# A change to a kernel

A Trainium2 kernel in raw Bass for eight cores. Each change is traced through the code before it is run; then its result is given, and at the end why.

## The inputs

From the reference program:

~~~python
D_MODEL = 2048
BATCH = 4
SEQ = 2048
DEPTH = 1
DEC_BATCH = 128
DEC_SEQ = 8
D_MIX = 2 * D_MODEL
GATE_WIDTH = D_MIX // 2
GATE_HEADS = 16
GATE_HEAD_DIM = GATE_WIDTH // GATE_HEADS
CHUNK = 128
SSM_WIDTH = D_MIX - GATE_WIDTH
SSM_HEAD_DIM = 64
SSM_HEADS = SSM_WIDTH // SSM_HEAD_DIM
SSM_GROUPS = 4
SSM_STATE = 128
SSM_CONV = 4
SSM_CHUNK = 128
SSM_CONV_DIM = SSM_WIDTH + 2 * SSM_GROUPS * SSM_STATE
IN_DIM = 2 * GATE_WIDTH + SSM_WIDTH + SSM_CONV_DIM + SSM_HEADS
D_FF = 11 * D_MODEL // 4
FFN_CONV = 3
EPS = 1e-6
def setup_inputs(seed: int = 0) -> dict:
    key = jax.random.key(seed)
    ks = jax.random.split(key, 32)
    nrm = jax.random.normal
    f32 = jnp.float32
    dt0 = jnp.exp(jax.random.uniform(ks[12], (DEPTH, SSM_HEADS), f32, np.log(1e-3), np.log(1e-1)))
    return {
        "x_prompt": nrm(ks[0], (BATCH, SEQ, D_MODEL), f32),
        "x_sample": nrm(ks[1], (DEC_BATCH, DEC_SEQ, D_MODEL), f32),
        "state_ssm": 0.1 * nrm(ks[2], (DEPTH, DEC_BATCH, SSM_HEADS, SSM_HEAD_DIM, SSM_STATE), f32),
        "state_ssm_conv": nrm(ks[3], (DEPTH, DEC_BATCH, SSM_CONV - 1, SSM_CONV_DIM), f32),
        "state_ffn_conv": nrm(ks[4], (DEPTH, DEC_BATCH, FFN_CONV - 1, 2 * D_FF), f32),
        "norm_mix_pre": 1.0 + 0.1 * nrm(ks[5], (DEPTH, D_MODEL), f32),
        "w_in": nrm(ks[6], (DEPTH, D_MODEL, IN_DIM), f32) * D_MODEL ** -0.5,
        "gate_ln_g": 1.0 + 0.1 * nrm(ks[7], (DEPTH, GATE_WIDTH), f32),
        "gate_ln_b": 0.01 * nrm(ks[8], (DEPTH, GATE_WIDTH), f32),
        "gate_w_s": nrm(ks[9], (DEPTH, GATE_HEADS, CHUNK, CHUNK), f32) * CHUNK ** -0.5,
        "gate_b_s": 1.0 + 0.1 * nrm(ks[10], (DEPTH, GATE_HEADS, CHUNK), f32),
        "ssm_conv_w": nrm(ks[11], (DEPTH, SSM_CONV, SSM_CONV_DIM), f32) * SSM_CONV ** -0.5,
        "ssm_conv_b": 0.01 * nrm(ks[13], (DEPTH, SSM_CONV_DIM), f32),
        "ssm_dt_bias": dt0 + jnp.log(-jnp.expm1(-dt0)),
        "ssm_a_log": jnp.log(jax.random.uniform(ks[14], (DEPTH, SSM_HEADS), f32, 1.0, 16.0)),
        "ssm_d": 1.0 + 0.1 * nrm(ks[15], (DEPTH, SSM_HEADS), f32),
        "ssm_norm_w": 1.0 + 0.1 * nrm(ks[16], (DEPTH, SSM_WIDTH), f32),
        "w_out": nrm(ks[17], (DEPTH, D_MIX, D_MODEL), f32) * D_MIX ** -0.5,
        "norm_mix_post": 1.0 + 0.1 * nrm(ks[18], (DEPTH, D_MODEL), f32),
        "norm_ffn_pre": 1.0 + 0.1 * nrm(ks[19], (DEPTH, D_MODEL), f32),
        "ffn_w_up": nrm(ks[20], (DEPTH, D_MODEL, 2 * D_FF), f32) * D_MODEL ** -0.5,
        "ffn_conv_w": nrm(ks[21], (DEPTH, FFN_CONV, 2 * D_FF), f32) * FFN_CONV ** -0.5,
        "ffn_conv_b": 0.01 * nrm(ks[22], (DEPTH, 2 * D_FF), f32),
        "ffn_w_down": nrm(ks[23], (DEPTH, D_FF, D_MODEL), f32) * D_FF ** -0.5,
        "norm_ffn_post": 1.0 + 0.1 * nrm(ks[24], (DEPTH, D_MODEL), f32),
    }
~~~

## The kernel

This version passes the check below. Parts that the changes do not touch are left out, as marked.

~~~python
import contextlib
import numpy as np
import concourse.bass as bass
import concourse.mybir as mybir
from concourse.bass_utils import run_bass_kernel_spmd
F32 = mybir.dt.float32
BF16 = mybir.dt.bfloat16
AF = mybir.ActivationFunctionType
ALU = mybir.AluOpType
D = 2048
DFF = 5632
EPS = 1e-6
NEG = -30000.0
NSLOT = 4
ADD, SUB, MUL, MAX, POW = ALU.add, ALU.subtract, ALU.mult, ALU.max, ALU.pow
# ... lines 16 to 32 left out
SSDT = {"A": 4, "B": 5}
# ... lines 34 to 42 left out
    def ev(self, *key):
        self.n += 1
        self.at[key] = self.n
        return 1
    def dma(self, *key):
        self.n += 16
        self.at[key] = self.n
        return 16
    def of(self, *key):
        return self.at[key] if self.strict else self.at.get(key, 1)
# ... lines 53 to 70 left out
def emit(nc, tables, strict):
    din = {}
    def inp(name, shape):
        din[name] = nc.dram_tensor(name, list(shape), F32, kind="ExternalInput").ap()
        return din[name]
    def outp(name, shape):
        return nc.dram_tensor(name, list(shape), F32, kind="ExternalOutput").ap()
    xl_d = inp("xl", [4, 128, 16 * 256])
# ... lines 79 to 85 stand in the diff
    inp("w_in", [36, 128, 4096])
    inp("w_v", [8, 128, 4096])
    wdt_d = inp("w_dt", [128, 512])
# ... lines 89 to 102 stand in the diff
    o_fconv_p = outp("o_fconv_p", [128, 88, 2])
# ... lines 104 to 111 left out
    def alloc(stack, name, shape, dt=F32):
        uid[0] += 1
        return stack.enter_context(nc.sbuf_tensor("t%d_%s" % (uid[0], name), list(shape), dt))
    def sb(name, shape, dt=F32):
# ... lines 116 to 122 stand in the diff
    selc = sb("selc", [128, 32], BF16)
    nsel = sb("nsel", [128, 32], BF16)
    selj = sb("selj", [128, 16])
# ... lines 126 to 140 stand in the diff
    nmp, nfp, lng, lnb, snw, dpair, nmo, nfo = (vec[:, i, :] for i in range(8))
    dtb, alog = (h32[:, i, :] for i in range(2))
    def place(at, name, shape, dt=F32):
        with contextlib.ExitStack() as st:
            if at > 0:
                alloc(st, "pad", [128, int(at * 512)], BF16)
            return alloc(st, name, shape, dt)
    def fit(gaps, *tiles):
        free = [list(x) for x in gaps]
        out = {}
        for (name, shape, dt) in tiles:
            n = 1
            for s in shape[1:]:
                n *= s
            kb = (n * (4 if dt is F32 else 2) + 63) // 64 / 16.0
            for f in free:
                if f[1] - f[0] >= kb:
                    out[name] = place(f[0], name, shape, dt)
                    f[0] += kb
                    break
            else:
                raise ValueError("no room for %s of %.2f KB in %s" % (name, kb, free))
        return out
    END = 164.75
    St = place(0, "St", [128, 2048])
    Sb = place(8, "Sb", [128, 2048], BF16)
    sm = {g: place(at, "sm", [128, 4, 5, 32]) for g, at in (("L1", 12), ("L2", 14.5), ("A", 12), ("B", 14.5))}
    dtr = place(17, "dtr", [128, 2, 5, 32])
    csT = place(18.25, "csT", [128, 5, 128], BF16)
    xdt7 = place(19.5, "xdt7", [128, 2048], BF16)
    BT7 = place(23.5, "BT7", [128, 4, 128], BF16)
    cstage = place(57, "cstage", [128, 4, 128])
# ... lines 173 to 176 left out
    h7 = place(137.25, "h7", [128, 16, 128], BF16)
# ... lines 178 to 183 stand in the diff
    xdl = [place(68 + i, "xdl", [128, 4, 128], BF16) for i in range(3)]
# ... lines 185 to 187 left out
    Q46 = place(71, "Q46", [128, 512])
    Q7 = place(162.75, "Q7", [128, 512])
# ... lines 190 to 192 left out
    BT = {"A": place(73.25, "BT", [128, 4, 514], BF16), "B": place(109, "BT", [128, 4, 640], BF16)}
    CT = {"A": place(77.5, "CT", [128, 4, 514], BF16), "B": place(114, "CT", [128, 4, 640], BF16)}
# ... lines 195 to 197 left out
    cst = {"A": [place(84.5, "cstr", [128, 640]), place(87, "cstm", [128, 640], BF16)],
           "B": [place(43, "cstr", [128, 640]), place(45.5, "cstm", [128, 640], BF16)]}
    sconv = place(141.5, "sconv", [128, 24, 48])
    gv = {"A": place(89, "gv", [128, 5, 2048], BF16), "B": place(141.5, "gv", [128, 5, 2048], BF16)}
    raw = {"A": place(109, "raw", [128, 5, 512]), "B": place(40.5, "raw", [128, 5, 512])}
# ... lines 203 to 206 left out
    SCR = [("xdtp0", [128, 8, 128], BF16), ("xdtp1", [128, 8, 128], BF16), ("Ep0", [128, 512], F32),
           ("Ep1", [128, 512], F32), ("ysA0", [128, 512], F32), ("ysA1", [128, 512], F32), ("sq0", [128, 512], F32)]
# ... lines 209 to 219 stand in the diff
    Ej = place(162.75, "Ej", [128, 16, 32])
    daj = place(147, "daj", [128, 16, 32])
    GT = {"A": fit([(148, 160), (57, 81.5)], ("wst", [128, 2048], F32), ("Q", [128, 16, 128], F32),
# ... lines 223 to 234 left out
    CH = {"A": {"sq": [place(19.5, "sqw", [128, 512]), place(21.5, "sqw", [128, 512])], "acc": place(12, "accw", [128, 512]),
# ... lines 236 to 245 left out
    FI = {"A": {"sq": [place(141 + 2 * i, "sqf", [128, 510]) for i in range(2)], "acc": place(145, "accf", [128, 510]),
# ... lines 247 to 254 left out
    const_in = sig("const_in")
    x_in = [[sig("x_in%d_%d" % (i, p)) for p in range(4)] for i in range(2)]
# ... lines 257 to 269 left out
    sx = sig("small_mm_done")
    ae = sig("act_evac")
    aq = sig("act_step")
    de = sig("dve_evac")
    dq = sig("dve_step")
    po = sig("pool_step")
# ... lines 276 to 296 left out
    def pe_wdone(count=1):
        for j in range(wcur[0] - count, wcur[0]):
            wfree[j] = mm.n
# ... lines 300 to 305 left out
    def pe_bank(pe, nb, *freed):
        b = ring["n"] % nb
        ring["n"] += 1
        if b in ring["free"]:
            s, key = ring["free"][b]
            pe.wait_ge(s.h, s.of(*key))
        ring["free"][b] = (freed[0], freed[1:])
        bank_of[freed[1:]] = b
        return ps[:, b, :]
# ... lines 315 to 324 left out
    def pe_norm(pe, g, p):
        w = PIECES[g][p][1]
        pe.wait_ge(dq.h, dq.of("nacc", g, p))
# ... lines 328 to 334 stand in the diff
            return (g, p - 1)
        b = {"L2": "L1", "A": "L2", "B": "A"}[g]
        return (b, len(PIECES[b]) - 1)
# ... lines 338 to 401 left out
        src = xsl[u % 3]
        dst = bf(ps[:, 6, 0:256])
# ... lines 404 to 476 left out
    def pe_halo(pe):
# ... lines 478 to 484 left out
            pe.matmul(ps[:, 3, 64 + 2 * gq:66 + 2 * gq], BT7[:, gq, :], CT["A"][:, gq, 0:2])
        for b in range(16):
            o = pe.matmul(ps[:, 3, 72 + 2 * b:74 + 2 * b], selp["A"][:, b, :], csT[:, 4, 126:128])
        o.then_inc(sx.h, sx.ev("seg7"))
        pe.wait_ge(po.h, po.of("Sb7", 3))
        for b in range(16):
            o = pe.matmul(ps[:, 4, 2 * b:2 * b + 2], Sb[:, b * 128:(b + 1) * 128], CT["A"][:, b // 4, 0:2])
        o.then_inc(sx.h, sx.ev("yo7"))
        pe.wait_ge(dq.h, dq.of("Lh7"))
# ... lines 494 to 504 left out
    def pe_vunit(pe, g, b, i, Wa, Wb):
        if g == "A":
# ... lines 507 to 513 stand in the diff
        o.then_inc(mm.h, mm.ev("v", g, b, i))
    def pe_ssd(pe, g):
        m = M[g]
        nstep = 4 * SSDT[g]
        pe.wait_ge(dq.h, dq.of("csT", g))
# ... lines 519 to 537 left out
        def front(s):
# ... lines 539 to 562 left out
            if kd == "p":
# ... lines 564 to 569 left out
                for b in range(4):
                    h = 8 * q + 2 * b
                    o = pe.matmul(ps[:, 6, b * 128:(b + 1) * 128], selp[g][:, h // 2, :], csT[:, i, :])
# ... lines 573 to 586 stand in the diff
                pe.wait_ge(de.h, de.of("D", g, s - 1))
            for b in range(4):
                for e in range(2):
                    hh = 2 * b + e
# ... lines 591 to 596 stand in the diff
                    pe.wait_ge(ae.h, ae.of("Ep", g, s + 1))
                elif g == "B":
                    pe.wait_ge(ae.h, ae.of("cb", g, 4))
                else:
                    pe.wait_ge(de.h, de.of("Stadd", g, 14))
                pe.matmul(ps[:, 6, :], m["Bt%d" % (i % 2)][:, q * 128:(q + 1) * 128], m["xdtd%d" % (s % 2)][:, :]
                          ).then_inc(sx.h, sx.ev("st", g, s))
        def mean(s):
# ... lines 605 to 615 stand in the diff
            vt = min(i, 3) if s < 16 else None
            if s < nstep:
                if q == 0:
                    if i < 4:
                        Wa = pe_w(pe)
# ... lines 621 to 635 stand in the diff
        pe.wait_ge(de.h, de.of("Stadd", g, 15))
        pe.wait_ge(aq.h, aq.of("ln", "rst", g, 15))
# ... lines 638 to 703 left out
        yo = ps[:, 3, 0:64]
# ... lines 705 to 811 left out
    XT = {("B", 0): xstB[0], ("B", 1): xstB[1], ("B", 2): xstB[0]}
    for _g in ("L1", "L2", "A"):
        for _p in range(2):
            XT[_g, _p] = xst[_p]
# ... lines 816 to 832 stand in the diff
# ... lines 833 to 835 left out
    def ln_exp(a):
        table(a, "natural_log_exp_and_others")
    def act_rs(a, out, parts, eps, *key):
        ln_exp(a)
        for c0, n, src in parts:
            o = a.activation(out[:, c0:c0 + n], src, AF.Ln, bias=eps)
        o.then_inc(aq.h, aq.ev("ln", *key))
        a.wait_ge(aq.h, aq.n)
        a.activation(out, out, AF.Exp, scale=-0.5).then_inc(aq.h, aq.ev(*key))
    def act_nrs(a, g, p):
        w = PIECES[g][p][1]
        a.wait_ge(sx.h, sx.of("nmean", g, p))
        if (g, p) != ("L1", 0):
            a.wait_ge(dq.h, dq.of("hT", *norm_before(g, p)))
        ln_exp(a)
        act_rs(a, nrs[:, 0:w], [(0, w, ps[:, 4, 0:w])], EPS, "nrs", g, p)
    def act_chain_rs(a, g, which):
        a.wait_ge(sx.h, sx.of("mean", which, g))
        dst = CH[g]["acc"] if (which, g) == ("x", "A") else (FI[g]["rs"] if which == "f" else CH[g]["rs"])
# ... lines 855 to 868 left out
        a.activation(e1, e1, AF.Exp, scale=-1.0).then_inc(aq.h, aq.ev())
# ... lines 870 to 897 left out
    def act_silu(a, g, u):
# ... lines 899 to 901 left out
        src = cacc[u % 3]
# ... lines 903 to 917 left out
        else:
            dst = BT[g] if c < 20 else CT[g]
# ... lines 920 to 922 left out
    def act_Stl(a, g, u):
        c = ORD[g][u]
        if c >= 16:
            return
        a.wait_ge(sx.h, sx.of("Stl", g, c))
        if g == "L1":
            a.copy(St[:, c * 128:(c + 1) * 128], ps[:, 7, 0:128]).then_inc(aq.h, aq.ev("Stl", g, c))
            return
        if c >= 4 and c % 4 == 0:
            a.wait_ge(po.h, po.of("St7", c // 4 - 1))
        k = (c % 4) * 128
        a.copy(Q46[:, k:k + 128], ps[:, 7, 0:128])
        a.copy(Q7[:, k:k + 128], ps[:, 7, 128:256]).then_inc(aq.h, aq.ev("Stl", g, c))
# ... lines 936 to 941 stand in the diff
            if u == 3:
# ... lines 943 to 950 stand in the diff
                act_nrs(a, nxt, 0)
# ... lines 952 to 989 left out
    def act_ssd(a, g):
        m = M[g]
        nstep = 4 * SSDT[g]
# ... lines 993 to 1005 left out
        def sq(s):
            a.wait_ge(po.h, po.of("ysz", g, s))
            if s:
                a.wait_ge(sx.h, sx.of("mean", g, s - 1))
            a.activation(m["sq0"][:, :], m["ysA%d" % (s % 2)][:, :], AF.Square).then_inc(aq.h, aq.ev("sq", g, s))
        def gelus(b):
# ... lines 1012 to 1034 stand in the diff
                    if i >= 2 and i < 4:
                        a.wait_ge(sx.h, sx.of("st", g, 4 * i - 5))
                    bt = BtS if i == 4 else m["Bt%d" % (i % 2)]
                    a.copy(bt[:, :], bf(ps[:, 2, 0:256])).then_inc(ae.h, ae.ev("Bt", g, i))
# ... lines 1039 to 1053 left out
                if i < 4:
                    a.wait_ge(sx.h, sx.of("Rp", g, s))
                    if s >= 2:
# ... lines 1057 to 1070 stand in the diff
        if g == "B":
            for q in range(4):
                a.wait_ge(sx.h, sx.of("RpS", q))
                if q == 0:
                    a.wait_ge(de.h, de.of("D", g, 19))
# ... lines 1076 to 1156 left out
        dst = ch["sq"][f % 2] if f else ch["acc"]
# ... lines 1158 to 1180 left out
    def act_down(a, g):
# ... lines 1182 to 1186 left out
        for f in range(16):
            for ck, (c0, n) in enumerate(DCH[g]):
                a.wait_ge(mm.h, mm.of("fo", g, f, ck))
                bk = pb("fo", g, f, ck)[:, 0:n]
# ... lines 1191 to 1193 left out
                dst = fi["sq"][f % 2] if f else fi["acc"]
# ... lines 1195 to 1211 stand in the diff
                act_xmain(a, g)
# ... lines 1213 to 1227 left out
    def h64(v, n=8):
        return v.rearrange("p (h q) -> p h q", q=64)
    def per_head(v, n):
        return mk(v, [(1, n), (0, 64)])
    def dve_nadd(v, g, p, k):
        w = PIECES[g][p][1]
# ... lines 1234 to 1240 stand in the diff
    def dve_nout(v, g, p, k0, k1):
        c0, w = PIECES[g][p]
        if k0 == 0:
            v.wait_ge(aq.h, aq.of("nrs", g, p))
        for k in range(k0, k1):
            o = v.scalar_tensor_tensor(H[g][:, k, c0:c0 + w], XT[g, p][:, k, 0:w], nmp[:, k:k + 1], nrs[:, 0:w], MUL, MUL)
        if k1 == 16:
            o.then_inc(dq.h, dq.ev("hT", g, p))
# ... lines 1249 to 1275 left out
        bk = psf[:, region["tap", g, c]:region["tap", g, c] + lead + npr + (128 if s else 0)]
# ... lines 1277 to 1343 left out
        src = ps[:, 6:8, :].rearrange("p a b -> p (a b)")[:, 0:640]
# ... lines 1345 to 1357 left out
        v.tensor_copy(d[64:96, :], r[64:96, :]).then_inc(dq.h, dq.ev("csT", g))
# ... lines 1359 to 1387 left out
        v.tensor_tensor(t[:, :, :], xs["A"][:, :, 0:2], mk(dpair, [(1, 16), (0, 2)]), MUL).then_inc(dq.h, dq.ev())
# ... lines 1389 to 1395 left out
        v.tensor_tensor(y[:, :, :], y[:, :, :], mix["A"][:, 16:32, 0:2], MUL).then_inc(dq.h, dq.ev())
# ... lines 1397 to 1401 left out
        v.tensor_tensor(mix["A"][:, 16:32, 0:2].rearrange("p (g b) t -> p g b t", g=4),
                        y[:, :, :].rearrange("p (g b) t -> p g b t", g=4),
                        mk(m7["rs"][:, 0, :], [(2, 4), (0, 4), (1, 2)]), MUL).then_inc(dq.h, dq.ev("halo"))
    def dve_ssd(v, g):
        m = M[g]
        nstep = 4 * SSDT[g]
# ... lines 1408 to 1415 left out
        def front(s):
# ... lines 1417 to 1433 left out
            if i < 4:
                ep = m["Ep%d" % (s % 2)]
                v.wait_ge(sx.h, sx.of("yo", g, s))
                v.wait_ge(ae.h, ae.of("Ep", g, s))
                v.tensor_tensor(ep[:, :], ps[:, 7, :], ep[:, :], MUL).then_inc(de.h, de.ev("yo", g, s))
        def vraw(b, i):
            v.wait_ge(mm.h, mm.of("v", g, b, i))
# ... lines 1441 to 1447 stand in the diff
            y = m["ysS"][:, q, :] if i == 4 else m["ysA%d" % (s % 2)]
            if i < 4 and s >= 2:
                v.wait_ge(dq.h, dq.of("yout", g, s - 2))
            for b in range(4):
                f = 4 * q + b
# ... lines 1453 to 1458 stand in the diff
                d = St[:, q * 512:(q + 1) * 512]
                v.tensor_tensor(d, d, ps[:, 6, :], ADD).then_inc(de.h, de.ev("Stadd", g, s))
        def out(s):
            i, q = s // 4, s % 4
            v.wait_ge(aq.h, aq.of("rst", g, s))
# ... lines 1464 to 1469 left out
        for s in range(nstep + 3):
# ... lines 1471 to 1501 stand in the diff
            for r in range(2):
                v.wait_ge(ws_in[0].h, ws_in[0].of(g))
                v.tensor_tensor(t["wsTp"][:, 8 * r:8 * r + 8, :], mk(t["wst"][:, r * 1024:(r + 1) * 1024], [(128, 8), (1, 128)]),
                                mk(Umat["p"], [(0, 8), (1, 128)]), MUL).then_inc(dq.h, dq.ev("wsl", g, r))
# ... lines 1506 to 1517 left out
            v.tensor_copy(mix["B"][:, :, 0:2], mixt[:, :, :]).then_inc(dq.h, dq.ev("mixcp"))
# ... lines 1519 to 1569 left out
            v.tensor_copy(mixt[:, :, :], mix["A"][:, :, 512:514]).then_inc(dq.h, dq.ev())
# ... lines 1571 to 1579 left out
                o = v.scalar_tensor_tensor(mix[g][:, 16 + f, 514:642], M["B"]["ysS"][:, q, b * 128:(b + 1) * 128],
                                           snw[:, f:f + 1], t["EpS"][:, q, 0:128], MUL, MUL)
# ... lines 1582 to 1588 left out
            v.tensor_tensor(a[:, :], a[:, :], CH[g]["sq"][f % 2][:, :], ADD).then_inc(dq.h, dq.ev("accw", g, f))
# ... lines 1590 to 1597 left out
            pl.tensor_tensor(a[:, :], a[:, :], CH["A"]["sq"][f % 2][:, :], ADD).then_inc(po.h, po.ev("accx", f))
# ... lines 1599 to 1604 left out
            v.tensor_tensor(a[:, :], a[:, :], CH[g]["sq"][f % 2][:, :], ADD).then_inc(dq.h, dq.ev("accx", g, f))
# ... lines 1606 to 1616 left out
        v.scalar_tensor_tensor(h2["A"][:, f, :], x1A[f % 4][:, :], nfp[:, f:f + 1], CH["A"]["acc"][:, :], MUL, MUL
                               ).then_inc(dq.h, dq.ev("h2", "A", f))
# ... lines 1619 to 1621 left out
            v.tensor_copy(h2["B"][:, :, 0:2], h2["A"][:, :, 510:512])
        v.scalar_tensor_tensor(h2["B"][:, f, 2:644], mo["B"][:, f, :], nfp[:, f:f + 1], CH["B"]["rs"][:, :], MUL, MUL
                               ).then_inc(dq.h, dq.ev("h2", "B", f))
# ... lines 1625 to 1702 left out
                v.tensor_tensor(a[:, :], a[:, :], FI[g]["sq"][f % 2][:, :], ADD).then_inc(dq.h, dq.ev("accf", g, f))
# ... lines 1704 to 1709 left out
    def dve_final(v):
        for f in range(16):
            dve_yn(v, "B", f)
            if f % 2 == 0:
                v.wait_ge(xr_in[f % 6].h, xr_in[f % 6].of("y", "B", f))
# ... lines 1715 to 1726 stand in the diff
        v.tensor_copy(Mnb["s"][:, :], cstage[:, 2, :])
        v.tensor_copy(selc[:, :], cstage[:, 3, 0:32])
# ... lines 1729 to 1744 stand in the diff
# ... lines 1745 to 1761 left out
    def pool_load(pl, count=1):
        for _ in range(count):
            j = wnext[0]
            if j == len(WORD):
                return
            if j >= NSLOT:
                pl.wait_ge(mm.h, wfree.get(j - NSLOT, 1))
            w, idx, n = WORD[j]
            pl.dma_start(out=wslot[j % NSLOT][:, 0:n], in_=din[w][idx, :, :]
                         ).then_inc(wload[j % NSLOT].h, wload[j % NSLOT].dma(j))
            wnext[0] += 1
    def pool_conv(pl, g, u):
# ... lines 1774 to 1776 left out
        pl.wait_ge(de.h, de.of("tap", g, c))
        pl.tensor_tensor(cacc[u % 3][:, o:npr], cacc[u % 3][:, o:npr], caccb[g][u % 2][:, o:npr], ADD
                         ).then_inc(po.h, po.ev("conv", g, c))
    def pool_St7(pl, q):
        d = St[:, q * 512:(q + 1) * 512]
        pl.wait_ge(aq.h, aq.of("Stl", "L2", 4 * q + 3))
        pl.wait_ge(po.h, po.of("e46", q))
        pl.tensor_tensor(d, d, Q46[:, :], ADD).then_inc(po.h, po.ev())
        pl.wait_ge(po.h, po.n)
        pl.tensor_copy(Sb[:, q * 512:(q + 1) * 512], d).then_inc(po.h, po.ev("Sb7", q))
        pl.tensor_tensor(h64(d), h64(d), per_head(sm["L2"][:, 3, 1, 8 * q:8 * q + 8], 8), MUL).then_inc(po.h, po.ev())
        pl.wait_ge(po.h, po.n)
        pl.tensor_tensor(d, d, Q7[:, :], ADD).then_inc(po.h, po.ev("St7", q))
    def pool_lite(pl, g):
        for u in range(20):
            if u % 2 == 1:
                pool_load(pl)
            pool_conv(pl, g, u)
            if g == "L2" and u in (12, 16):
                pool_St7(pl, u // 4 - 3)
            if g == "L2" and u == 4:
                pl.wait_ge(aq.h, aq.of("Stl", "L1", 15))
                pl.wait_ge(aq.h, aq.of("etot", g))
                for q in range(4):
                    d = St[:, q * 512:(q + 1) * 512]
                    pl.tensor_tensor(h64(d), h64(d), per_head(sm[g][:, 3, 0, 8 * q:8 * q + 8], 8), MUL
                                     ).then_inc(po.h, po.ev("e46", q))
        if g == "L2":
            pl.wait_ge(dq.h, dq.of("hT", "L2", 1))
            pl.tensor_copy(hA[:, :, 0:5], hL[:, :, 1019:1024]).then_inc(po.h, po.ev())
            pl.tensor_copy(h7[:, :, :], hL[:, :, 896:1024]).then_inc(po.h, po.ev("hA"))
            for q in (2, 3):
                pool_St7(pl, q)
            pl.wait_ge(po.h, po.n)
            pl.tensor_scalar(St[:, :], St[:, :], flg[:, 0:1], None, MUL).then_inc(po.h, po.ev("Stf"))
    def pool_x1(pl, g, f):
# ... lines 1813 to 1816 left out
        pl.tensor_tensor(mo[g][:, f, :], mo[g][:, f, :], r[s][:, :], ADD).then_inc(po.h, po.ev("x1", g, f))
# ... lines 1818 to 1828 left out
        nstep = 4 * SSDT[g]
# ... lines 1830 to 1889 left out
                pl.tensor_tensor(y4, y4, mix["B"][:, 16 + 4 * q:20 + 4 * q, 514:642], MUL
                                 ).then_inc(po.h, po.ev("ysz", "B", 16 + q))
# ... lines 1892 to 1908 left out
    def pool_y(pl, g, f):
# ... lines 1910 to 1912 left out
# ... lines 1913 to 1920 stand in the diff
# ... lines 1921 to 1941 left out
    def sp_x(s, g, p):
        if g == "L1":
            src = xl_d[p]
        elif g == "L2":
            src = xl_d[2 + p]
        elif g == "A":
            src = xm_d[p]
        else:
            src = xm_d[2 + p] if p < 2 else xsm_d
        w = PIECES[g][p][1]
        for k in range(4):
            s.dma_start(out=XT[g, p][:, 4 * k:4 * k + 4, 0:w],
                        in_=src[:, 4 * k * w:(4 * k + 4) * w].rearrange("p (a b) -> p a b", b=w)
                        ).then_inc(x_in[p % 2][k].h, x_in[p % 2][k].dma(g, p))
    def sp_after(s, st):
        n = STAGES.index(st) + 1
# ... lines 1958 to 1970 stand in the diff
                sp_x(s, g, p)
        s.wait_ge(aq.h, aq.of("silu", "A", 15))
        s.dma_start(out=GT["A"]["wst"][:, :], in_=wsT_d["p"][:, :]).then_inc(ws_in[0].h, ws_in[0].dma("A"))
# ... lines 1974 to 2106 left out
def _consts():
    t = np.arange(128)
    same = (t[:, None] // 8) == (t[None, :] // 8)
    Up = t[:, None] <= t[None, :]
    Us = Up & same
    SLp = t[:, None] > t[None, :]
    SLs = SLp & same
    out = np.zeros((9, 128, 128), np.float32)
    for i, a in enumerate((Up, Us, SLp, SLs, same, np.eye(128), np.where(Up, 0.0, NEG), np.where(Us, 0.0, NEG))):
        out[i] = a
    h = np.arange(32)
    for r in range(3):
        out[8, 32 * r + h, h] = 1.0
        out[8, 32 * r + h, 32 + h] = -1.0
    out[8, t, 64 + t // 8] = 1.0
    return np.ascontiguousarray(out.transpose(1, 0, 2))
def kernel(x_prompt, x_sample, state_ssm, state_ssm_conv, state_ffn_conv,
# ... lines 2124 to 2128 left out
    A = lambda a: np.ascontiguousarray(np.asarray(a, dtype=f))
# ... lines 2130 to 2132 left out
    vecs = np.stack([fm(norm_mix_pre[0], 16), fm(norm_ffn_pre[0], 16), fm(gate_ln_g[0], 16), fm(gate_ln_b[0], 16),
                     fm(ssm_norm_w[0], 16), fm(np.repeat(np.asarray(ssm_d[0], f), 64), 16), fm(norm_mix_post[0], 16),
                     fm(norm_ffn_post[0], 16)], axis=1)
    rep = lambda v: A(np.broadcast_to(np.asarray(v, f).reshape(1, -1), (128, np.asarray(v).size)))
    ws = np.asarray(gate_w_s[0], f)
    wsTp = A(ws.transpose(2, 0, 1).reshape(128, 2048))
    wsTs = np.zeros((128, 16, 128), f)
# ... lines 2140 to 2142 left out
    lnrep = np.stack([np.broadcast_to(np.asarray(v, f).reshape(4, 1, 512), (4, 128, 512))
                      for v in (gate_ln_g[0], gate_ln_b[0])])
    scw = np.concatenate([np.asarray(ssm_conv_w[0], f), np.asarray(ssm_conv_b[0], f)[None]], axis=0)
    scw = A(scw.reshape(5, 24, 128).transpose(2, 1, 0))
    fcw = np.concatenate([np.asarray(ffn_conv_w[0], f), np.asarray(ffn_conv_b[0], f)[None]], axis=0)
    fcw = A(fcw.reshape(4, 88, 128).transpose(2, 1, 0))
    h32 = np.stack([rep(ssm_dt_bias[0]), rep(ssm_a_log[0])], axis=1)
# ... lines 2150 to 2156 left out
    up = np.asarray(ffn_w_up[0], f)
    w_upb = np.concatenate([blocked(up[:, :DFF], 128), blocked(up[:, DFF:], 128)], axis=2)
# ... lines 2159 to 2166 stand in the diff
    for core in range(8):
        b = core // 2
        second = core % 2
# ... lines 2170 to 2177 left out
# ... lines 2178 to 2184 stand in the diff
        in_maps.append(m)
    if _runner is not None:
# ... lines 2187 to 2205 left out
        second = core % 2
# ... lines 2207 to 2224 left out
~~~

## The check

Each version is built for the chip and then run in the instruction-level simulator with its race detector on. The run must end, and the outputs must be finite and agree with the reference within bounds. A version can fail by a data race, a semaphore race, a deadlock, NaN or inf, wrong values, a read of memory that it has not written, or a refusal by the build. The simulator fills memory that was never written with NaN and refuses most reads of bytes that still belong to an earlier tile. The race detector takes semaphore waits and drains, with what follows from them, as order. Queue order serves between TensorE's matmuls and transposes, except in the row-tile case below; on another engine it does not order a compute instruction's write after an earlier compute instruction's read, whatever the distance. It also counts as data races, when nothing orders them, two engines on one PSUM bank and 32-partition quadrant, reads included; two matmuls from different row tiles of one tiling mode into one bank and quadrant; and two Pool instructions in which different Q7 cores both read or both write the same 16 partitions, the cores being counted from each operand's start partition. A wait on an engine's compute instruction covers its earlier compute instructions. Most reads of SBUF or PSUM bytes last written under another tensor's name are refused, padding included.

## Change 1, to the kernel above

~~~diff
--- before.py
+++ after.py
@@ -79,7 +79,6 @@
     xm_d = inp("xm", [4, 128, 16 * 256])
     xsm_d = inp("xsm", [128, 16 * 128])
     xres = {"A": inp("xra", [16, 128, 512]), "B": inp("xrb", [16, 128, 642])}
-    flag = inp("flag", [128, 1])
     sstT = inp("sstT", [16, 128, 2048])
     sconvT = inp("sconvT", [128, 24, 48])
     fconvT = inp("fconvT", [128, 88, 32])
@@ -89,14 +88,11 @@
     inp("w_out", [16, 128, 4096])
     inp("w_up", [44, 128, 4096])
     inp("w_down", [32, 128, 2816])
-    vecs = inp("vecs", [128, 8, 16])
+    cpk_d = inp("cpk", [128, 1305])
+    cst_d = inp("cst", [128, 512])
     wsT_d = {"p": inp("wsTp", [128, 2048]), "s": inp("wsTs", [128, 2048])}
     bsp_d = inp("bsp", [128, 2048])
     lnrep_d = inp("lnrep", [2, 4, 128, 512])
-    scw_d = inp("scw", [128, 24, 5])
-    fcw_d = inp("fcw", [128, 88, 4])
-    h32_d = inp("h32", [128, 2, 32])
-    cmat_d = inp("cmat", [128, 9, 128])
     yT = {"A": outp("yTa", [16, 128, 510]), "B": outp("yTb", [16, 128, 642])}
     o_sst_p = outp("o_sst_p", [128, 2048])
     o_sconv_p = outp("o_sconv_p", [128, 24, 3])
@@ -116,7 +112,7 @@
         return alloc(es, name, shape, dt)
     wslot = [sb("wslot%d" % i, [128, 4096], BF16) for i in range(NSLOT)]
     wdt = sb("wdt", [128, 512], BF16)
-    cm = sb("cm", [128, 5, 128])
+    cpk = sb("cpk", [128, 1305])
     identb = sb("identb", [128, 128], BF16)
     onesb = sb("onesb", [128, 128], BF16)
     Mnb = {k: sb("Mnb" + k, [128, 128], BF16) for k in "ps"}
@@ -126,15 +122,16 @@
     c2048 = sb("c2048", [128, 128])
     c512 = sb("c512", [128, 128])
     onesf = sb("onesf", [128, 128])
-    vec = sb("vec", [128, 8, 16])
-    scw = sb("scw", [128, 24, 5])
-    fcw = sb("fcw", [128, 88, 4])
-    h32 = sb("h32", [128, 2, 32])
     arep = sb("arep", [128, 32])
-    flg = sb("flg", [128, 1])
     hist_s = sb("hist_s", [128, 24, 3])
     hist_f = sb("hist_f", [128, 88, 2])
     ps = es.enter_context(nc.psum_tensor("psum", [128, 8, 512], F32))
+    cm = cpk[:, 0:640].rearrange("p (a b) -> p a b", b=128)
+    vec = cpk[:, 640:768].rearrange("p (a b) -> p a b", b=16)
+    scw = cpk[:, 768:888].rearrange("p (a b) -> p a b", b=5)
+    fcw = cpk[:, 888:1240].rearrange("p (a b) -> p a b", b=4)
+    h32 = cpk[:, 1240:1304].rearrange("p (a b) -> p a b", b=32)
+    flg = cpk[:, 1304:1305]
     Umat = {"p": cm[:, 0, :], "s": cm[:, 1, :]}
     Smat = {"p": cm[:, 2, :], "s": cm[:, 3, :]}
     Tmat = {"p": onesf[:, :], "s": cm[:, 4, :]}
@@ -178,6 +175,8 @@
     hB = place(121, "hB", [128, 16, 643], BF16)
     H = {"L1": hL, "L2": hL, "A": hA, "B": hB}
     nq = place(141.5, "nq", [128, 3, 4, 256])
+    nq1 = place(71, "nq1", [128, 3, 4, 256])
+    NQ = lambda g, p: nq1 if (g, p) == ("L1", 1) else nq
     nrs = place(153.5, "nrs", [128, 256])
     BtL = {"L1": place(57, "BtL", [128, 4, 512], BF16), "L2": place(61, "BtL", [128, 4, 512], BF16)}
     xsl = [place(65 + i, "xsl", [128, 512], BF16) for i in range(3)]
@@ -209,11 +208,11 @@
     SCR += [("E%d" % i, [128, 4, 128], BF16) for i in range(2)] + [("Lh%d" % i, [128, 4, 128], BF16) for i in range(4)]
     SCR += [("xdtd0", [128, 512], BF16), ("xdtd1", [128, 512], BF16), ("Bt0", [128, 512], BF16), ("Bt1", [128, 512], BF16), ("cb", [128, 512], BF16),
             ("rst0", [128, 128], F32), ("rst1", [128, 128], F32)]
-    M = {"A": fit([(27.25, 40.5), (81.75, 89), (141.25, 148), (119.5, 121)], *SCR),
-         "B": fit([(24.5, 40.5), (81.5, 89), (54.5, 60.5), (20.5, 24.5), (161.5, 162.5), (119.5, 121)],
+    M = {"A": fit([(27.25, 40.5), (81.75, 89), (141.25, 148), (119.6875, 121)], *SCR),
+         "B": fit([(24.5, 40.5), (81.5, 89), (54.5, 60.5), (20.5, 24.5), (161.5, 162.5), (119.6875, 121)],
                   ("ysS", [128, 4, 512], F32), *SCR)}
-    gs = place(119, "gs", [128, 5, 8])
-    gst = place(119.25, "gst", [128, 5, 8])
+    gs = place(119, "gs", [128, 5, 4, 6])
+    gst = place(119.5, "gst", [128, 5, 8])
     selp = {"A": place(156, "selp", [128, 16, 128], BF16), "B": place(50.5, "selp", [128, 16, 128], BF16)}
     xdtdS = place(8, "xdtdS", [128, 2048], BF16)
     BtS = place(19.5, "BtS", [128, 512], BF16)
@@ -328,7 +327,7 @@
         if (g, p) != ("L1", 0):
             pe.wait_ge(aq.h, aq.of("ln", "nrs", *norm_before(g, p)))
         for k in range(4):
-            o = pe.matmul(ps[:, 4, 0:w], c2048[:, :], nq[:, 0, k, 0:w], start=(k == 0), stop=(k == 3))
+            o = pe.matmul(ps[:, 4, 0:w], c2048[:, :], NQ(g, p)[:, 0, k, 0:w], start=(k == 0), stop=(k == 3))
         o.then_inc(sx.h, sx.ev("nmean", g, p))
     def norm_before(g, p):
         if p:
@@ -507,7 +506,7 @@
             h, c0 = (h7, 0) if i == 4 else (hA, 5 + 128 * i)
         else:
             h, c0 = hB, 3 + 128 * i
-        bk = pe_bank(pe, 2, de, "vraw", g, b, i)
+        bk = pe_bank(pe, 1, de, "vraw", g, b, i)
         for k in range(16):
             W = Wa if k < 8 else Wb
             o = pe.matmul(bk, h[:, k, c0:c0 + 128], W[:, (k % 8) * 512:(k % 8 + 1) * 512], start=(k == 0), stop=(k == 15))
@@ -573,14 +572,12 @@
                 o.then_inc(sx.h, sx.ev("Rp", g, s))
                 if s:
                     pe.wait_ge(de.h, de.of("yo", g, s - 1))
-                if s >= 3:
-                    pe.wait_ge(aq.h, aq.of("ln", "rst", g, s - 3))
                 pe.wait_ge(aq.h, aq.of("Sb", g, s))
                 for b in range(4):
                     o = pe.matmul(ps[:, 7, b * 128:(b + 1) * 128], Sb[:, (4 * q + b) * 128:(4 * q + b + 1) * 128],
                                   CT[g][:, q, t0:t0 + 128])
                 o.then_inc(sx.h, sx.ev("yo", g, s))
-        def back(s):
+        def diagonal(s):
             i, q = s // 4, s % 4
             pe.wait_ge(dq.h, dq.of("Lh", g, 2 * s + 1))
             if s:
@@ -591,6 +588,8 @@
                     o = pe.matmul(ps[:, 5, b * 128:(b + 1) * 128], m["xdtp%d" % (s % 2)][:, hh, :],
                                   m["Lh%d" % ((2 * s + hh // 4) % 4)][:, hh % 4, :], start=(e == 0), stop=(e == 1))
             o.then_inc(sx.h, sx.ev("yd", g, s))
+        def state(s):
+            i, q = s // 4, s % 4
             if skind(g, i) == "p":
                 pe.wait_ge(po.h, po.of("xdtd", g, s))
                 if s < 15:
@@ -605,11 +604,10 @@
             if skind(g, s // 4) == "s":
                 return
             pe.wait_ge(aq.h, aq.of("sq", g, s))
-            pe.wait_ge(de.h, de.of("yo", g, min(s + 2, 15)))
             if s:
                 pe.wait_ge(aq.h, aq.of("ln", "rst", g, s - 1))
             for b in range(4):
-                o = pe.matmul(ps[:, 7, 0:128], c512[:, :], m["sq0"][:, b * 128:(b + 1) * 128], start=(b == 0), stop=(b == 3))
+                o = pe.matmul(ps[:, 1, 0:128], c512[:, :], m["sq0"][:, b * 128:(b + 1) * 128], start=(b == 0), stop=(b == 3))
             o.then_inc(sx.h, sx.ev("mean", g, s))
         for s in range(nstep + 2):
             i, q = s // 4, s % 4
@@ -621,15 +619,17 @@
                         Wb = pe_w(pe)
                     tile_prep(i)
                 front(s)
+            if 1 <= s <= nstep:
+                diagonal(s - 1)
             if vt is not None:
                 pe_vunit(pe, g, vt, q, Wa, Wb)
-                if q == 3:
-                    pe_vunit(pe, g, vt, 4, Wa, Wb)
-                    pe_wdone(2)
             if 1 <= s <= nstep:
-                back(s - 1)
+                state(s - 1)
             if s >= 2:
                 mean(s - 2)
+            if vt is not None and q == 3:
+                pe_vunit(pe, g, vt, 4, Wa, Wb)
+                pe_wdone(2)
     def pe_gate(pe, g):
         t = GT[g]
         pe.wait_ge(de.h, de.of("D", g, 4 * SSDT[g] - 1))
@@ -816,17 +816,18 @@
     NS = (0, 1, 2, 1)
     def act_nsq(a, g, p, k):
         w = PIECES[g][p][1]
-        first = (g, p) == ("L1", 0)
         a.wait_ge(x_in[p % 2][k].h, x_in[p % 2][k].of(g, p))
         if (g, p, k) == ("B", 0, 0):
             a.wait_ge(de.h, de.of("mixg", "A", 15))
+        first = g == "L1"
+        before = None if first else (("L1", 0) if (g, p) == ("L2", 0) else norm_before(g, p))
         if k == 0 and not first:
-            a.wait_ge(sx.h, sx.of("nmean", *norm_before(g, p)))
+            a.wait_ge(sx.h, sx.of("nmean", *before))
         if k in (1, 2) and not first:
-            a.wait_ge(dq.h, dq.of("nadd", *norm_before(g, p), 3 if k == 1 else 2))
+            a.wait_ge(dq.h, dq.of("nadd", *before, 3 if k == 1 else 2))
         if k == 3:
             a.wait_ge(dq.h, dq.of("nadd", g, p, 1))
-        a.activation(nq[:, NS[k], :, 0:w], XT[g, p][:, 4 * k:4 * k + 4, 0:w], AF.Square
+        a.activation(NQ(g, p)[:, NS[k], :, 0:w], XT[g, p][:, 4 * k:4 * k + 4, 0:w], AF.Square
                      ).then_inc(aq.h, aq.ev("nsq", g, p, k))
     table_now = [None]
     def table(a, name):
@@ -936,6 +937,8 @@
     def act_lite(a, g):
         nxt = {"L1": "L2", "L2": "A"}[g]
         for u in range(20):
+            if u >= 4:
+                act_Stl(a, g, u - 4)
             act_tap0(a, g, u)
             if u == 0:
                 act_softplus(a, g)
@@ -943,8 +946,6 @@
                 act_decay(a, g)
             if u >= 1:
                 act_silu(a, g, u - 1)
-            if u >= 4:
-                act_Stl(a, g, u - 4)
             if 1 <= u <= 4:
                 act_nsq(a, nxt, 0, u - 1)
             if u == 8:
@@ -1012,23 +1013,15 @@
             for i in range(5):
                 a.wait_ge(de.h, de.of("vraw", g, b, i))
                 table(a, "gelu_and_others")
-                a.activation(gv[g][:, i, b * 512:(b + 1) * 512], raw[g][:, i, :], AF.Gelu, accum_out=gs[:, i, b:b + 1]
-                             ).then_inc(aq.h, aq.ev("gel", g, b, i))
-            for i in range(5):
-                a.wait_ge(aq.h, aq.of("gel", g, b, i))
-                a.activation(raw[g][:, i, :], gv[g][:, i, b * 512:(b + 1) * 512], AF.Square,
-                             accum_out=gs[:, i, 4 + b:5 + b]).then_inc(ae.h, ae.ev("gv", g, b, i))
+                a.activation(gv[g][:, i, b * 512:(b + 1) * 512], raw[g][:, i, :], AF.Gelu
+                             ).then_inc(ae.h, ae.ev("gv", g, b, i))
         def rst(s):
             a.wait_ge(sx.h, sx.of("mean", g, s))
             if s >= 2:
                 a.wait_ge(dq.h, dq.of("yout", g, s - 2))
-            act_rs(a, m["rst%d" % (s % 2)][:, :], [(0, 128, ps[:, 7, 0:128])], 4 * EPS, "rst", g, s)
+            act_rs(a, m["rst%d" % (s % 2)][:, :], [(0, 128, ps[:, 1, 0:128])], 4 * EPS, "rst", g, s)
         for s in range(nstep + 3):
             i, q = s // 4, s % 4
-            if 3 <= s < 19:
-                if q == 1 and s > 3:
-                    ln_exp(a)
-                rst(s - 3)
             if s < nstep:
                 if q == 0:
                     a.wait_ge(sx.h, sx.of("Bt", g, i))
@@ -1057,14 +1050,16 @@
                         a.wait_ge(po.h, po.of("yadd", g, s - 2))
                     ln_exp(a)
                     a.activation(m["Ep%d" % (s % 2)][:, :], ps[:, 6, :], AF.Exp).then_inc(ae.h, ae.ev("Ep", g, s))
+            if 2 <= s < 18:
+                sq(s - 2)
+            if 3 <= s < 19:
+                rst(s - 3)
             if q == 0 and 1 <= i <= 4:
                 gelus(i - 1)
             if 1 <= s <= 12:
                 a.wait_ge(de.h, de.of("Stadd", g, s - 1))
                 p = (s - 1) % 4
                 a.copy(Sb[:, p * 512:(p + 1) * 512], St[:, p * 512:(p + 1) * 512]).then_inc(aq.h, aq.ev("Sb", g, s + 3))
-            if 2 <= s < 18:
-                sq(s - 2)
     def act_gate(a, g):
         t = GT[g]
         ln_exp(a)
@@ -1195,17 +1190,21 @@
                 a.activation(dst[:, c0:c0 + n], bk, AF.Square).then_inc(ae.h, ae.ev("fo", g, f, ck))
     def scalar_prog(a):
         table_now[0] = None
-        a.wait_ge(const_in.h, const_in.of("all"))
-        ln_exp(a)
-        a.activation(arep[:, :], alog, AF.Exp).then_inc(aq.h, aq.ev("arep"))
         for n, st in enumerate(STAGES):
             stage_start(a, n, "act")
             g = st[1]
             if st == "n1":
-                for p in range(2):
-                    for k in range(4):
-                        act_nsq(a, "L1", p, k)
-                    act_nrs(a, "L1", p)
+                for k in range(4):
+                    act_nsq(a, "L1", 0, k)
+                ln_exp(a)
+                a.wait_ge(const_in.h, const_in.of("all"))
+                a.activation(arep[:, :], alog, AF.Exp).then_inc(aq.h, aq.ev("arep"))
+                act_nsq(a, "L1", 1, 0)
+                act_nsq(a, "L1", 1, 1)
+                act_nrs(a, "L1", 0)
+                act_nsq(a, "L1", 1, 2)
+                act_nsq(a, "L1", 1, 3)
+                act_nrs(a, "L1", 1)
             elif st[0] == "L":
                 act_lite(a, st)
             elif st[0] == "x":
@@ -1234,7 +1233,8 @@
         v.wait_ge(aq.h, aq.of("nsq", g, p, k))
         if k > 1:
             v.wait_ge(dq.h, dq.of("nadd", g, p, k - 1))
-        v.tensor_tensor(nq[:, 0, :, 0:w], nq[:, 0, :, 0:w], nq[:, NS[k], :, 0:w], ADD
+        n = NQ(g, p)
+        v.tensor_tensor(n[:, 0, :, 0:w], n[:, 0, :, 0:w], n[:, NS[k], :, 0:w], ADD
                         ).then_inc(dq.h, dq.ev("nadd", g, p, k))
         if k == 3:
             dq.at["nacc", g, p] = dq.n
@@ -1441,7 +1441,10 @@
             if b:
                 v.wait_ge(ae.h, ae.of("gv", g, b - 1, i))
             v.tensor_copy(raw[g][:, i, :], pb("vraw", g, b, i)).then_inc(de.h, de.ev("vraw", g, b, i))
-        def back(s):
+        def stats(b, i):
+            v.wait_ge(ae.h, ae.of("gv", g, b, i))
+            v.bn_stats(gs[:, i, b, :], gv[g][:, i, b * 512:(b + 1) * 512]).then_inc(dq.h, dq.ev("gs", g, b, i))
+        def diagonal(s):
             i, q = s // 4, s % 4
             t0 = tcol(g, i)
             v.wait_ge(sx.h, sx.of("yd", g, s))
@@ -1453,6 +1456,8 @@
                 o = v.scalar_tensor_tensor(y[:, b * 128:(b + 1) * 128], xs[g][:, f, t0:t0 + 128], dpair[:, f:f + 1],
                                            ps[:, 5, b * 128:(b + 1) * 128], MUL, ADD)
             o.then_inc(de.h, de.ev("D", g, s))
+        def state(s):
+            i, q = s // 4, s % 4
             if i < 4:
                 v.wait_ge(sx.h, sx.of("st", g, s))
                 v.wait_ge(po.h, po.of("Ste", g, s))
@@ -1471,31 +1476,25 @@
             i, q = s // 4, s % 4
             if s < nstep:
                 front(s)
-            if s < 16:
-                vraw(i, q)
-                if q == 3:
-                    vraw(i, 4)
             if 3 <= s < 19:
                 out(s - 3)
             if 1 <= s <= nstep:
-                back(s - 1)
+                diagonal(s - 1)
+            if s < 16:
+                vraw(i, q)
+            if 1 <= s <= nstep:
+                state(s - 1)
+            if s < 16 and q == 3:
+                vraw(i, 4)
+            if 4 <= s < 19 and q < 3:
+                for k in (2 * q, 2 * q + 1) if q < 2 else (4,):
+                    stats(i - 1, k)
     def dve_gate(v, g):
         t = GT[g]
-        u2, w2 = gst[:, :, 0:4], gst[:, :, 4:6]
-        gs4 = gs[:, :, :].rearrange("p i (f b) -> p i f b", f=2)
-        v.wait_ge(ae.h, ae.of("gv", g, 3, 4))
-        v.tensor_tensor(u2.rearrange("p i (f b) -> p i f b", f=2), gs4[:, :, :, 0:2], gs4[:, :, :, 2:4], ADD
-                        ).then_inc(dq.h, dq.ev())
-        v.wait_ge(dq.h, dq.n)
-        u4 = u2.rearrange("p i (f b) -> p i f b", f=2)
-        v.tensor_tensor(w2, u4[:, :, :, 0], u4[:, :, :, 1], ADD).then_inc(dq.h, dq.ev())
-        v.wait_ge(dq.h, dq.n)
-        v.tensor_scalar(w2, w2, 1.0 / D, None, MUL).then_inc(dq.h, dq.ev())
-        v.wait_ge(dq.h, dq.n)
-        mean, ex2 = gst[:, :, 4], gst[:, :, 5]
-        v.tensor_tensor(gst[:, :, 0], mean, mean, MUL).then_inc(dq.h, dq.ev())
-        v.wait_ge(dq.h, dq.n)
-        v.tensor_tensor(gst[:, :, 1], ex2, gst[:, :, 0], SUB).then_inc(dq.h, dq.ev("gvar", g))
+        v.wait_ge(dq.h, dq.of("gs", g, 3, 4))
+        for i in range(5):
+            v.bn_aggr(gst[:, i, 0:2], gs[:, i, :, :].rearrange("p a b -> p (a b)")).then_inc(dq.h, dq.ev("gvar", g))
+        mean = gst[:, :, 0]
         v.wait_ge(aq.h, aq.of("grs", g))
         v.scalar_tensor_tensor(gst[:, :, 7], mean, -1.0, gst[:, :, 6], MUL, MUL).then_inc(dq.h, dq.ev("gst", g))
         if g == "A":
@@ -1715,12 +1714,13 @@
                 v.wait_ge(dq.h, dq.n)
                 v.tensor_tensor(fo["B"][:, f, :], fo["B"][:, f, :], FI["B"]["x1"][f % 6][:, :], ADD
                                 ).then_inc(dq.h, dq.ev("y", "B", f))
-    def vector_prog(v):
+    def dve_init(v):
         v.memset(onesf[:, :], 1.0)
         v.memset(onesb[:, :], 1.0)
         v.memset(c2048[:, :], 1.0 / D)
         v.memset(c512[:, :], 1.0 / 512)
-        v.memset(csT[:, :, :], 0.0)
+        v.memset(csT[:, :, :], 0.0).then_inc(dq.h, dq.ev("init"))
+    def dve_consts(v):
         v.wait_ge(const_in.h, const_in.of("all"))
         v.tensor_copy(identb[:, :], cstage[:, 0, :])
         v.tensor_copy(Mnb["p"][:, :], cstage[:, 1, :])
@@ -1729,16 +1729,21 @@
         v.tensor_copy(nsel[:, :], cstage[:, 3, 32:64])
         v.tensor_copy(selj[:, :], cstage[:, 3, 64:80])
         v.wait_ge(aq.h, aq.of("arep"))
-        v.tensor_scalar(arep[:, :], arep[:, :], -1.0, None, MUL).then_inc(dq.h, dq.ev("init"))
-        v.wait_ge(dq.h, dq.of("init"))
+        v.tensor_scalar(arep[:, :], arep[:, :], -1.0, None, MUL).then_inc(dq.h, dq.ev("consts"))
+    def vector_prog(v):
+        dve_init(v)
         for n, st in enumerate(STAGES):
             stage_start(v, n, "dve")
             g = st[1]
             if st == "n1":
-                for p in range(2):
-                    for k in range(1, 4):
-                        dve_nadd(v, "L1", p, k)
-                    dve_nout(v, "L1", p, 0, 16)
+                for k in range(1, 4):
+                    dve_nadd(v, "L1", 0, k)
+                dve_consts(v)
+                dve_nadd(v, "L1", 1, 1)
+                dve_nout(v, "L1", 0, 0, 16)
+                dve_nadd(v, "L1", 1, 2)
+                dve_nadd(v, "L1", 1, 3)
+                dve_nout(v, "L1", 1, 0, 16)
             elif st[0] == "L":
                 dve_lite(v, st)
             elif st[0] == "x":
@@ -1913,8 +1918,11 @@
         pl.wait_ge(xr_in[s].h, xr_in[s].of("y", g, f))
         pl.tensor_tensor(fo[g][:, f, :], fo[g][:, f, :], r[s][:, :], ADD).then_inc(po.h, po.ev("y", g, f))
     def gpsimd_prog(pl):
+        pl.wait_ge(x_in[0][3].h, x_in[0][3].of("L1", 0))
         pl.dma_start(out=wdt[:, :], in_=wdt_d[:, :]).then_inc(wdt_in.h, wdt_in.dma("wdt"))
-        pool_load(pl, NSLOT)
+        pool_load(pl, 1)
+        pl.wait_ge(x_in[1][3].h, x_in[1][3].of("L1", 1))
+        pool_load(pl, NSLOT - 1)
         for n, st in enumerate(STAGES):
             stage_start(pl, n, "pool")
             g = st[1]
@@ -1958,13 +1966,10 @@
         for k in ("pe", "act", "dve", "pool"):
             s.wait_ge(fin[k].h, n)
     def sync_prog(s):
-        for p in range(2):
-            sp_x(s, "L1", p)
-        s.dma_start(out=cstage[:, :, :], in_=cmat_d[:, 5:9, :]).then_inc(const_in.h, const_in.dma("all"))
-        s.dma_start(out=cm[:, :, :], in_=cmat_d[:, 0:5, :]).then_inc(const_in.h, const_in.dma("all"))
-        for (dst, src) in ((vec, vecs), (scw, scw_d), (fcw, fcw_d), (h32, h32_d)):
-            s.dma_start(out=dst[:, :, :], in_=src[:, :, :]).then_inc(const_in.h, const_in.dma("all"))
-        s.dma_start(out=flg[:, :], in_=flag[:, :]).then_inc(const_in.h, const_in.dma("all"))
+        sp_x(s, "L1", 0)
+        s.dma_start(out=cpk[:, :], in_=cpk_d[:, :]).then_inc(const_in.h, const_in.dma("all"))
+        s.dma_start(out=cstage[:, :, :].rearrange("p a b -> p (a b)"), in_=cst_d[:, :]).then_inc(const_in.h, const_in.dma("all"))
+        sp_x(s, "L1", 1)
         for g, b in (("L2", "L1"), ("A", "L2")):
             for p in range(2):
                 s.wait_ge(dq.h, dq.of("hT", b, p))
@@ -2159,8 +2164,11 @@
     common = dict(w_in=blocked(w_in0[:, :9216], 256), w_v=A(wv),
                   w_dt=A(w_in0[:, 9216:].reshape(16, 128, 32).transpose(1, 0, 2).reshape(128, 512)),
                   w_out=blocked(w_out[0], 128), w_up=A(w_upb), w_down=blocked(ffn_w_down[0], 128, 2),
-                  vecs=A(vecs), wsTp=wsTp, wsTs=A(wsTs.reshape(128, 2048)),
-                  bsp=rep(np.asarray(gate_b_s[0], f).reshape(-1)), lnrep=A(lnrep), scw=scw, fcw=fcw, h32=A(h32), cmat=_consts())
+                  wsTp=wsTp, wsTs=A(wsTs.reshape(128, 2048)),
+                  bsp=rep(np.asarray(gate_b_s[0], f).reshape(-1)), lnrep=A(lnrep))
+    cmat = _consts()
+    common["cst"] = A(cmat[:, 5:9].reshape(128, 512))
+    pack = [x.reshape(128, -1) for x in (cmat[:, 0:5], vecs, scw, fcw, h32)]
     in_maps = []
     def pieces(xT, n, w):
         return A(xT.reshape(16, 128, n, w).transpose(2, 1, 0, 3).reshape(n, 128, 16 * w))
@@ -2178,7 +2186,7 @@
         m["xsm"] = pieces(sT, 1, 128)[0]
         m["xra"] = A(np.concatenate([prev[:, 1022:], main[:, :510]], axis=1).reshape(16, 128, 512))
         m["xrb"] = A(np.concatenate([main[:, 510:], sT], axis=1).reshape(16, 128, 642))
-        m["flag"] = np.full((128, 1), float(second), f)
+        m["cpk"] = A(np.concatenate(pack + [np.full((128, 1), float(second), f)], axis=1))
         m["sstT"] = A(np.asarray(state_ssm[0, js], f).reshape(16, 2048, 128).transpose(0, 2, 1))
         m["sconvT"] = A(np.asarray(state_ssm_conv[0, js], f).reshape(48, 24, 128).transpose(2, 1, 0))
         m["fconvT"] = A(np.asarray(state_ffn_conv[0, js], f).reshape(32, 88, 128).transpose(2, 1, 0))
~~~

### Trace

1. The diff, in order.
- Inputs: seven constant inputs become `cpk` [128,1305] and `cst` [128,512]; `cm`, `vec`, `scw`, `fcw`, `h32`, `flg` become views of `cpk`.
- `nq1` at 71 KB serves the squares of ("L1",1).
- `gs` is now [128,5,4,6], `gst` sits at 119.5, and one fit gap starts at 119.6875.
- PE: `pe_bank(pe, 1, ...)` for v, the mean in bank 1 instead of 7, and `back` split into `diagonal` and `state`.
- ACT: `act_nsq` conditions, `act_Stl` moved to the head of the `act_lite` loop, Square pass dropped from `gelus`, `sq`/`rst` moved, start-up reordered.
- DVE: `bn_stats`/`bn_aggr`, split `back`, start-up split into `dve_init` and `dve_consts`.
- Pool waits on `x_in` before its weight loads. SP issues two packed loads.

2. Packing. 640+128+120+352+64+1 = 1305, and the views end at 640, 768, 888, 1240, 1304 and 1305. The host concatenates in that order. `cst` takes cmat rows 5 to 8, 4·128 = 512. The two DMAs raise `const_in` to 32 and the key "all" holds the later value, so the wait is for both in full.

3. Start-up. Is anything read before the constants land? `dve_nout` reads `nmp` only after `dve_consts`, which waits `const_in`. ACT waits it before reading `alog`. `c2048` is memset first on DVE, and PE's wait on "nacc" covers it. The removed self-wait on "init" protected `arep` and the copies; `dve_nadd(L1,1,2)` waits "nadd"(L1,1,1), issued after the "consts" instruction, so that wait covers it. Circular waits here? ACT's "arep" follows nsq(L1,0,3), which needs nadd(L1,0,1); DVE issues that first. ACT then gives nsq(1,0), nsq(1,1), nrs(0); DVE takes nadd(1,1), then nout(0). No cycle.

4. `nq` reuse. (L2,0,0) waits nmean(L1,0); k=1 waits nadd(L1,0,3), the last reader of part 1; k=2 waits nadd(L1,0,2). `nrs` still waits hT of the preceding piece. `nq1` takes 12 KB, 71 to 83; its last reader is nmean(L1,1), ahead of hT(L1,1). Some neighbours' placement lines are left out.

5. `gs` is 5·4·6·4 = 480 bytes, 119 to 119.469; `gst` is 160 bytes, 119.5 to 119.656. The gap from 119.6875 is clear of both. `bn_aggr` gives the mean in column 0 and the variance in column 1; "gvar" holds the last of five increments, and DVE's wait on "grs" follows it. DVE's wait for "gs"(3,4) covers the earlier stats.

6. Bank 1. v now stays in bank 0, so mean(s) owns bank 1; a new mean waits "ln" of s-1. On leaving, PE waits `aq.of("ln", "rst", g, 15)`, which covers the last ACT read. Bank 7 no longer holds the mean, so the dropped waits had nothing left to protect.

7. SSD order at s=4. DVE: front, out(1), diagonal(3), vraw, state(3), stats(0,0) and (0,1). ACT: Ep(4), sq(2), rst(1), gelus(0), then Sb. gelus(0) needs vraw(0,4), issued by DVE at s=3; Sb needs Stadd(3), ahead of DVE's stats. PE's mean(2) needs sq(2), whose producers come earlier. No cycle appears.

8. `act_lite`. After the change, iteration u runs `act_Stl(a, g, u - 4)` and only then `act_tap0(a, g, u)`. `act_Stl` can block on `po.of("St7", c // 4 - 1)` when g is L2 and c is 4, 8 or 12. Pool issues that for c = 4 and 8 at `if g == "L2" and u in (12, 16): pool_St7(pl, u // 4 - 3)`, after `pool_conv(pl, g, u)` in the same iteration. So St7(0) comes after conv unit 12 and St7(1) after conv unit 16.

9. Which unit is c=4? `ORD` is left out, but 20 units hold 16 with c<16 and four with c≥16. Groups share `Q46`/`Q7` and each waits on its predecessor, so c goes up by groups, and c=4 cannot come later than unit 8 if c ascends. Nor earlier: in the old loop, Stl of unit k ran in iteration k+4 after tap0(k+4). With k<8, ACT would have blocked before tap0(12), and conv unit 12 needs tap0(12) (next step). The old loop ended, so k=8: the four c≥16 units lead, c=0 is unit 4, c=4 is unit 8, c=8 is unit 12.

10. Does `pool_conv` of unit 12 need tap0(12)? It waits `de.of("tap", g, c)` and adds `caccb[g][u % 2]` into `cacc[u % 3]`. The bodies of `act_tap0` and the DVE tap are left out, but the sum consumes the partial taps of that unit. `act_silu` reads `cacc[u % 3]` as the finished convolution, so the tap made by ACT must be in it before the Pool addition or within the operand added. This is an inference from names and the printed add.

11. The trips in L2.
- u=4: Stl of unit 0, c=16, returns.
- u=8: Stl of unit 4, c=0, no St7 wait.
- u=11: c=3 is copied, which meets `Stl`,"L2",3.
- u=12: Stl of unit 8 has c=4 and waits St7(0).

Pool at u=12 is in pool_conv(12), waiting on DVE's tap of unit 12, which needs ACT's tap0(12). That instruction now stands behind ACT's blocked wait. Before the change tap0(12) was already issued at that point, and the cycle was open.

12. Can something break it? St7(0) has no other producer, and Pool's program reaches it only past conv(12). The Trainium skill's TensorE page gives ScalarE a strict FIFO queue, so tap0(12) cannot pass the wait. The same pattern would recur at u=16 with c=8.

13. Weighing. Packing, start-up, norm buffers, bank moves and statistics closed on printed lines. The moved `act_Stl` closes a cycle ACT → Pool St7(0) → conv(12) → DVE tap(12) → ACT tap0(12), on every schedule. What remains uncertain is the left-out `ORD` and tap bodies. The forecast is a deadlock in stage L2.

Verdict before the run: it deadlocks (chance of passing: 12 in 100).

### Result

The version deadlocked.

~~~text
DeadlockException: Deadlock detected!
simulate(): machine quiescent with 5 timeline(s) still parked — deadlock:
  Core 0: ACT waits for PL, PL waits for DVE, DVE waits for ACT.
  Core 0: ACT is stuck at I-17971 (EventSemaphore, just before kernel.py:935): pool_step (Sem152) is 36 and must be >= 41. PL I-26567 (TensorTensor, kernel.py:1783) would add 1, but comes 1 instruction after I-26566, where PL is stuck; 333 more instructions would add to it.
  Core 0: PL is stuck at I-26566 (EventSemaphore, just before kernel.py:1783): dve_evac (Sem150) is 62 and must be >= 63. DVE I-21552 (TensorScalarPtr, kernel.py:1284) would add 1, but comes 2 instructions after I-21550, where DVE is stuck; 761 more instructions would add to it.
  Core 0: DVE is stuck at I-21550 (EventSemaphore, just before kernel.py:1284): act_step (Sem149) is 128 and must be >= 130. ACT I-17973 (TensorCopy, kernel.py:936) would add 1, but comes 2 instructions after I-17971, where ACT is stuck; 802 more instructions would add to it.
  Core 0: PE is stuck at I-1331 (EventSemaphore, just before kernel.py:419): act_step (Sem149) is 128 and must be >= 129. ACT I-17973 (TensorCopy, kernel.py:936) would add 1, but comes 2 instructions after I-17971, where ACT is stuck; 802 more instructions would add to it.
  Core 0: SP is stuck at I-27937 (EventSemaphore, just before kernel.py:1978): act_step (Sem149) is 128 and must be >= 212. ACT I-17973 (TensorCopy, kernel.py:936) would add 1, but comes 2 instructions after I-17971, where ACT is stuck; 802 more instructions would add to it.
~~~

## Trying a fix

Step 11 found this fault. The `pool_step` 36 is ACT's count before conv(12); 41 is St7(0), five Pool increments on. DVE's `act_step` 130 is likely tap0(12), behind the Stl copy at 129. A repair can issue tap0 first; the old place also keeps silu(u-1) first.

~~~diff
--- before.py
+++ after.py
@@ -938,6 +938,4 @@
         nxt = {"L1": "L2", "L2": "A"}[g]
         for u in range(20):
-            if u >= 4:
-                act_Stl(a, g, u - 4)
             act_tap0(a, g, u)
             if u == 0:
@@ -947,4 +945,6 @@
             if u >= 1:
                 act_silu(a, g, u - 1)
+            if u >= 4:
+                act_Stl(a, g, u - 4)
             if 1 <= u <= 4:
                 act_nsq(a, nxt, 0, u - 1)
~~~

With `act_tap0` of unit 12 issued before the wait for St7(0), DVE and Pool can finish conv(12), and St7(0) follows; unit 16 goes the same way. This is the order that passed before, and no buffer or count changes. The risk is a fault that the deadlock hid: stages A and B have not yet run with the mean in bank 1, the split `state` or the `bn_stats` path. Their printed waits close, so a pass is likely. Chance of passing: 83 in 100.

The patched version passed the check.

The pass confirms that `act_tap0` ahead of `act_Stl` opens the cycle, with the rest of the change in place; the patched version was not run on a chip. The patch cures the fault, but gives up the early call of `act_Stl` in L1 as well, which the failing run completed. The try's "ACT's count" is loose: `pool_step` is Pool's semaphore, which ACT waits on. That 130 is tap0(12) rested on left-out lines.

## Why change 1 failed

The deciding rule is that an engine cannot pass its own blocked wait. It lies in the code's waits together with the Trainium skill's strict FIFO for ScalarE, VectorE and GpSimdE.

In the passing kernel the same waits stood, St7(0) included, but tap0(12) was issued first, so DVE and Pool could finish convolution 12 while ACT waited. A chip would hang too (not run).

The trace in hindsight. The forecast was right. Step 11 decided it: c=4 at u=12 waits on St7(0), behind convolution 12. One count in the trace is false, without bearing on the forecast: step 1 says seven constant inputs, but the diff removes six (`flag`, `vecs`, `scw`, `fcw`, `h32`, `cmat`); seven is the number of loads that read them.

Steps 9 and 10 rested on left-out lines (`ORD`, the tap bodies), and step 11's "c=16" for unit 0 is a guess at the order among the four. The failing run bears out that convolution 12 stands behind ACT's blocked wait. Step 12's recurrence at u=16 was not reached. The patched version leaves the constants, norm buffers, bank moves and statistics of steps 2 to 7 as the change made them, and passed with them.

To carry over. When a call that waits on another engine is moved ahead of an instruction in a software-pipelined loop, follow that wait's producer back at each trip where the wait is live. Check that none of its prerequisites is the instruction now queued behind the wait.
